# A change to a kernel

A Trainium2 kernel in Tile for eight cores. Each change is traced through the code before it is run; then its result is given, and at the end why.

## The inputs

From the reference program:

~~~python
D_MODEL = 2048
BATCH = 1
SEQ = 512
DEPTH = 1
CHUNK = 64
Q_BLOCK = 128
D_MIX = D_MODEL
HGRN_WIDTH = D_MIX // 2
HGRN_DK = 128
HGRN_HEADS = HGRN_WIDTH // HGRN_DK
HGRN_DV = HGRN_WIDTH // HGRN_HEADS
FOX_WIDTH = D_MIX - HGRN_WIDTH
FOX_HEAD_DIM = 128
FOX_HEADS = FOX_WIDTH // FOX_HEAD_DIM
D_FF = ((8 * D_MODEL // 3 + 255) // 256) * 256
CONV_WIDTH = 3
EPS = 1e-6
FOX_GATE_BIAS_OFFSET = 2.0
IN_SIZES = (HGRN_HEADS * HGRN_DK, HGRN_HEADS * HGRN_DK, HGRN_WIDTH, HGRN_WIDTH,
            FOX_WIDTH, FOX_WIDTH, FOX_WIDTH, FOX_HEADS)
D_IN = sum(IN_SIZES)
kernel_name = "hymba_hgrn2_fox_convffn_block"
_drawn_inputs = setup_float32
def setup_float32(seed: int = 0) -> dict:
    key = jax.random.key(0)
    ks = jax.random.split(key, 16)
    nrm = lambda k, shape, s: jax.random.normal(k, shape, jnp.float32) * s
    return {
        'x': nrm(ks[0], (BATCH, SEQ, D_MODEL), 1.0),
        'norm1_gain': 1.0 + nrm(ks[1], (DEPTH, D_MODEL), 0.02),
        'w_in': nrm(ks[2], (DEPTH, D_MODEL, D_IN), D_MODEL ** -0.5),
        'hgrn_lb_param': nrm(ks[3], (DEPTH + 1, HGRN_HEADS * HGRN_DK), 0.5),
        'hgrn_norm_gain': 1.0 + nrm(ks[4], (DEPTH, HGRN_DV), 0.02),
        'fox_gate_bias': FOX_GATE_BIAS_OFFSET + nrm(ks[5], (DEPTH, FOX_HEADS), 0.1),
        'w_out': nrm(ks[6], (DEPTH, D_MIX, D_MODEL), D_MIX ** -0.5),
        'norm2_gain': 1.0 + nrm(ks[7], (DEPTH, D_MODEL), 0.02),
        'w_ffn_gate': nrm(ks[8], (DEPTH, D_MODEL, D_FF), D_MODEL ** -0.5),
        'w_ffn_up': nrm(ks[9], (DEPTH, D_MODEL, D_FF), D_MODEL ** -0.5),
        'ffn_conv_w': nrm(ks[10], (DEPTH, CONV_WIDTH, D_FF), CONV_WIDTH ** -0.5),
        'ffn_conv_b': nrm(ks[11], (DEPTH, D_FF), 0.02),
        'w_ffn_down': nrm(ks[12], (DEPTH, D_FF, D_MODEL), D_FF ** -0.5),
        'final_norm_gain': 1.0 + nrm(ks[13], (D_MODEL,), 0.02),
    }
def setup_float32(seed=0):
    import zlib
    import numpy as np
    out = dict(_drawn_inputs(seed))
    spreads = {}
    factors = {'norm1_gain': 2.73,
     'hgrn_norm_gain': 6.597,
     'fox_gate_bias': 3.868,
     'norm2_gain': 4.107,
     'ffn_conv_b': 6.111,
     'final_norm_gain': 2.776}
    for name, (base, spread) in spreads.items():
        noise = np.random.default_rng([zlib.crc32(name.encode()), seed]).standard_normal(out[name].shape)
        drawn = base * np.exp(spread * noise) if base else spread * noise
        out[name] = __import__('jax').numpy.asarray(drawn.astype(out[name].dtype))
    for name, factor in factors.items():
        out[name] = (out[name] * factor).astype(out[name].dtype)
    return out
def setup_inputs():
    return {k: jnp.asarray(v).astype(jnp.bfloat16) for k, v in setup_float32(0).items()}
~~~

## The kernel

This version passes the check below. Parts that the changes do not touch are left out, as marked.

~~~python
from concourse import mybir
import concourse.bass as bass
BF = mybir.dt.bfloat16
F32 = mybir.dt.float32
Alu = mybir.AluOpType
Act = mybir.ActivationFunctionType
AX = mybir.AxisListType
GROUPS = [list(range(8))]
EPS = 1e-6
BIG = float(2 ** 60)
def input_shard_spec():
    S = ("core_a", "core_b", "hbm")
    return {
        "hgrn_lb_param": (None, S),
        "fox_gate_bias": (None, S),
        "w_out": (None, None, S),
        "norm2_gain": (None, S),
        "w_ffn_gate": (None, None, S),
        "w_ffn_up": (None, None, S),
        "ffn_conv_w": (None, None, S),
        "ffn_conv_b": (None, S),
        "w_ffn_down": (None, None, S),
        "final_norm_gain": (S,),
    }
def kernel(tc, ins, outs):
    nc = tc.nc
    pe, dve, act, pool, sp = nc.tensor, nc.vector, nc.scalar, nc.gpsimd, nc.sync
    out = outs[0]
    pid = nc.sync.partition_id()
    blk, par = pid // 2, pid % 2
# ... lines 31 to 33 left out
    with main_stack:
        cst = main_stack.enter_context(tc.sbuf_pool(name="cst", bufs=1))
        wp = main_stack.enter_context(tc.sbuf_pool(name="wp", bufs=1))
        sc = main_stack.enter_context(tc.sbuf_pool(name="sc", bufs=1))
        ps_stack = ExitStack()
        psE = ps_stack.enter_context(tc.psum_pool(name="psE", bufs=1))
        early = early_stack.enter_context(tc.sbuf_pool(name="early", bufs=1))
        PSB = {"pj": 3, "hgA": 1, "hgB": 1, "po": 1, "ps": 1, "pv": 1}
        def bank(tag, name):
            return psE.tile([128, 512], F32, name=name, tag=tag, bufs=PSB[tag])
        def bankh(tag, name):
            return psE.tile([128, 1024], BF, name=name, tag=tag, bufs=PSB[tag])
        def big(name):
            return psA.tile([128, 512], F32, name=name, tag="big", bufs=5)
        def small(name):
            return psA.tile([128, 512], F32, name=name, tag="small", bufs=3)
        ident = cst.tile([128, 128], BF, name="ident")
        identf = cst.tile([128, 128], F32, name="identf")
        onesf = cst.tile([128, 128], F32, name="onesf")
        onesb = cst.tile([128, 128], BF, name="onesb")
        nto = cst.tile([128, 256], BF, name="nto")
        negm = cst.tile([128, 128], BF, name="negm")
        hmask = cst.tile([128, 128], BF, name="hmask")
        rmask = cst.tile([128, 512], F32, name="rmask")
        epst = cst.tile([128, 1], F32, name="epst")
# ... lines 59 to 76 left out
        prm1 = cst.tile([8, 128], BF, name="prm1")
        prm2 = cst.tile([8, 128], BF, name="prm2")
        convr = cst.tile([4, 704], BF, name="convr")
        fbias = cst.tile([128, 1], BF, name="fbias")
        fgain = cst.tile([128, 256], BF, name="fgain")
        act.preload_act_table_set("natural_log_exp_and_others")
        def load_params():
            sp.dma_start(out=prm1[:],
                         in_=ins["norm1_gain"][0, bass.ds(par * 1024, 1024)].rearrange("(k p) -> k p", p=128))
            act.dma_start(out=prm2[2:4, :], in_=ins["hgrn_lb_param"][:, :])
            act.dma_start(out=prm2[4:5, :], in_=ins["hgrn_norm_gain"][:, :])
            act.dma_start(out=prm2[0:2, :], in_=ins["norm2_gain"][0].rearrange("(k p) -> k p", p=128))
            with nc.allow_non_contiguous_dma("scalar broadcast"):
                act.dma_start(out=fbias[:], in_=ins["fox_gate_bias"][0].partition_broadcast(128))
        x = ins["x"][0]
        w_in = ins["w_in"][0]
        xs = early.tile([128, 2048], BF, name="xs")
        hsend = [early.tile([128, 512], BF, name="hsend%d" % q) for q in range(2)]
        hT = [early.tile([128, 8, 512], BF, name="hT%d" % q) for q in range(2)]
        recv1 = [early.tile([128, 8, 512], BF, name="recv1_%d" % h) for h in range(2)]
        recv2 = [wp.tile([128, 8, 516], BF, name="recv2_%d" % h) for h in range(2)]
        OFF = {"qa": 0, "f": 1024, "ia": 2048, "g": 3072, "qb": 4096, "kb": 5120, "vb": 6144, "fb": 7168}
        wt = {c: early.tile([128, 16, 128], BF, name="w_" + c) for c in ("f", "qa", "kb", "qb", "g")}
        wia = early.tile([128, 16, 129], BF, name="wia")
        wvb = early.tile([128, 16, 128], BF, name="wvb")
        w_out_sb = early.tile([128, 16, 256], BF, name="w_out_sb")
        xo = early.tile([128, 4, 256], BF, name="xo")
        def load_w(dst, c, n=128):
            idx = bass.ds(pid + OFF[c], 1) if n == 1 else bass.ds(pid * 128 + OFF[c], 128)
            return sp.dma_start(out=dst, in_=w_in[:, idx].rearrange("(k p) f -> p k f", p=128))
        def load_wq(dst, c, ko, q):
            k0 = 8 * ko + 4 * q
            return sp.dma_start(out=dst[:, k0:k0 + 4, :], in_=w_in[128 * k0:128 * k0 + 512, bass.ds(
                pid * 128 + OFF[c], 128)].rearrange("(k p) f -> p k f", p=128))
        for q in range(2):
            sp.dma_start(out=xs[:, 1024 * q:1024 * q + 1024],
                         in_=x[bass.ds(blk * 128, 128), bass.ds(par * 1024 if q == 0 else 1024 - par * 1024, 1024)])
        load_params()
        load_w(wt["f"][:], "f")
        for ko in range(2):
            load_wq(wt["qa"], "qa", ko, 0)
        with nc.allow_non_contiguous_dma("gate column"):
            load_w(wia[:, :, 128:129], "fb", 1)
        def load_attn(after):
            loads = [load_wq(wt["qa"], "qa", ko, 1) for ko in range(2)] + [load_w(wia[:, :, 0:128], "ia")]
            loads.append(sp.dma_start(out=convr[0:3, :], in_=ins["ffn_conv_w"][0]))
            loads.append(sp.dma_start(out=convr[3:4, :], in_=ins["ffn_conv_b"][:, :]))
            loads.append(load_w(wt["kb"][:], "kb"))
            loads.append(load_w(wt["qb"][:], "qb"))
            loads.append(load_w(wt["g"][:], "g"))
            loads.append(load_w(wvb[:], "vb"))
            for q in range(2):
                loads.append(sp.dma_start(
                    out=w_out_sb[:, 8 * q:8 * q + 8, :],
                    in_=ins["w_out"][0, 1024 * q:1024 * q + 1024].rearrange("(k p) f -> p k f", p=128)))
            loads.append(sp.dma_start(out=xo[:], in_=x[:, bass.ds(pid * 256, 256)].rearrange("(b p) f -> p b f", p=128)))
            loads.append(sp.dma_start(out=wgu[:, :, 0:64], in_=g_in[:, :, 640:704]))
            loads.append(sp.dma_start(out=wgu[:, :, 64:128], in_=u_in[:, :, 640:704]))
            for k0 in (0, 8):
                loads.append(sp.dma_start(out=wg[:, k0:k0 + 8, 0:256], in_=g_in[:, k0:k0 + 8, 0:256]))
                loads.append(sp.dma_start(out=wu[:, k0:k0 + 8, 0:256], in_=u_in[:, k0:k0 + 8, 0:256]))
            pace(loads, after)
        def load_mid(after):
            loads = [sp.dma_start(out=wg[:, 0:8, 256:640], in_=g_in[:, 0:8, 256:640]),
                     sp.dma_start(out=wu[:, 0:8, 256:640], in_=u_in[:, 0:8, 256:640])]
            pace(loads, after)
        def pace(loads, after):
            dep = mybir.DependencyInfo(mybir.DependencyClass.Sync, mybir.DependencyReason.DATA)
            for ld in loads:
                tc.add_manual_dep(ld.ins, after.ins.name, dep, reason="keep the exchange ahead of the loads")
        wg = wp.tile([128, 16, 640], BF, name="wg")
        wu = wp.tile([128, 16, 640], BF, name="wu")
        wgu = wp.tile([128, 16, 128], BF, name="wgu")
        wdt = wp.tile([128, 4, 256], BF, name="wdt")
        g_in = ins["w_ffn_gate"][0].rearrange("(k p) f -> p k f", p=128)
        u_in = ins["w_ffn_up"][0].rearrange("(k p) f -> p k f", p=128)
        d_in = ins["w_ffn_down"][0]
        def load_rest(after):
            loads = []
            loads.append(sp.dma_start(out=wg[:, 8:16, 256:640], in_=g_in[:, 8:16, 256:640]))
            loads.append(sp.dma_start(out=wu[:, 8:16, 256:640], in_=u_in[:, 8:16, 256:640]))
            for par in range(2):
                loads.append(sp.dma_start(out=wdt[64 * par:64 * par + 64, :, :],
                                          in_=d_in.rearrange("(a two q) f -> two q a f", two=2, q=704)[par, 640:704]))
            loads.append(sp.dma_start(out=fgain[:], in_=ins["final_norm_gain"][:].partition_broadcast(128)))
            pace(loads, after)
        def load_wd(r):
            return sp.dma_start(out=wd[:, r], in_=d_in[r * 704:r * 704 + 640, :].rearrange("(j p) f -> p j f", p=128))
        kT = cst.tile([128, 512], BF, name="kT")
        vtm = cst.tile([128, 4, 256], BF, name="vtm")
        negc = cst.tile([128, 512], F32, name="negc")
        zf = cst.tile([128, 4], F32, name="zf")
        x1T = cst.tile([128, 2, 512], BF, name="x1T")
        aT = cst.tile([128, 6, 514], BF, name="aT")
        rs2b = [cst.tile([128, 256], F32, name="rs2b%d" % h) for h in range(2)]
        send1 = [cst.tile([128, 512], BF, name="send1_%d" % h) for h in range(2)]
        send2 = [cst.tile([128, 516], BF, name="send2_%d" % h) for h in range(2)]
        send3 = [cst.tile([128, 6, 256], BF, name="send3_%d" % h) for h in range(2)]
        send4 = [cst.tile([128, 258 if b < 3 else 130], BF, name="send4_%d" % b) for b in range(5)]
        prmc = cst.tile([128, 24], F32, name="prmc")
        gain1 = prmc[:, 0:16]
        gain2 = prmc[:, 16:18]
        ngain = prmc[:, 20:21]
        fbf = cst.tile([128, 1], F32, name="fbf")
        lbt = cst.tile([128, 8], F32, name="lbt")
        lb2 = cst.tile([128, 2], F32, name="lb2")
        lb, oml = lb2[:, 0:1], lb2[:, 1:2]
        convc = cst.tile([128, 6, 4], F32, name="convc")
        def prep_gain1():
            pp = bankh("ps", "pp1")
            pe.transpose(pp[:, 0:8], prm1[:], ident[0:8, 0:8])
            dve.tensor_copy(prmc[:, 0:8], pp[:, 0:8])
# ... lines 189 to 203 left out
        def prep_conv():
            convp = small("convp")[:].bitcast(BF)
            for j in range(6):
                n = 128 if j < 5 else 64
                pe.transpose(convp[0:n, 4 * j:4 * j + 4], convr[:, 128 * j:128 * j + n], ident[0:4, 0:4])
            dve.tensor_copy(convc[:, 0:5, :], convp[:, 0:20].rearrange("p (j c) -> p j c", c=4))
            dve.tensor_copy(convc[0:64, 5, :], convp[0:64, 20:24])
        def rstd_cols(dst, src, n):
            lnv = sc.tile([128, 2], F32, name="lnv", tag="lnv", bufs=2)
            act.activation(lnv[:], src, Act.Ln, bias=epst[:], scale=1.0 / n)
            act.activation(dst, lnv[:], Act.Exp, scale=-0.5)
        def diag(cols):
            dgs = []
            for i in range(2):
                dg = sc.tile([128, 128], F32, name="dg", tag="dg", bufs=2)
                dve.tensor_scalar(out=dg[:], in0=identf[:], scalar1=cols[:, i:i + 1], scalar2=None, op0=Alu.mult)
                dgs.append(dg)
            return dgs
        LATE = ("ur", "t", "fe", "fs", "jk")
        def t32(tag, bufs=1):
            return (sc if tag in LATE else early).tile([128, 256], F32, name=tag, tag=tag, bufs=bufs)
        def t16(tag, bufs=1):
            return (sc if tag in LATE else early).tile([128, 256], BF, name=tag, tag=tag, bufs=bufs)
        SCALE = 128.0 ** -0.5
        flags = set()
        sides = []
        st = {}
        ctl = {"live": 0, "S": None}
        def step_sides():
            for g in list(sides):
                try:
                    next(g)
                except StopIteration:
                    sides.remove(g)
        def idle(n):
            for _ in range(n):
                yield
        def until(*names):
            while not all(n in flags for n in names):
                yield
        def softsig(e, z):
            act.activation(e[:], z, Act.Exp, scale=-1.0)
            yield
            dve.tensor_scalar(out=e[:], in0=e[:], scalar1=BIG, scalar2=1.0, op0=Alu.min, op1=Alu.add)
            yield
            act.activation(e[:], e[:], Act.Ln)
            act.activation(e[:], e[:], Act.Exp, scale=-1.0)
            yield
        def bank_pj(name, half=False):
            while ctl["live"] >= 3:
                step_sides()
            ctl["live"] += 1
            return bankh("pj", name) if half else bank("pj", name)
        def pre_norm():
            ss = sc.tile([128, 5], F32, name="ss", tag="ss")
            junk = w_out_sb[:].rearrange("p k f -> p (k f)")
            act.activation(junk[:, 0:1024], xs[:, 0:1024], Act.Square,
                           accum_out=ss[:, 0:1])
            dve.tensor_tensor_reduce(out=junk[:, 1024:1664],
                                     in0=xs[:, 1024:1664], in1=xs[:, 1024:1664], scale=1.0, scalar=0.0,
                                     op0=Alu.mult, op1=Alu.add, accum_out=ss[:, 1:2])
            act.activation(junk[:, 1664:2048], xs[:, 1664:2048], Act.Square, accum_out=ss[:, 2:3])
            dve.tensor_reduce(out=ss[:, 3:4], in_=ss[:, 0:3], axis=AX.X, op=Alu.add)
            act.activation(ss[:, 4:5], ss[:, 3:4], Act.Ln, bias=epst[:], scale=1.0 / 2048.0)
            rs = sc.tile([128, 1], F32, name="rs1", tag="rs1")
            act.activation(rs[:], ss[:, 4:5], Act.Exp, scale=-0.5)
            dg = sc.tile([128, 2, 128], BF, name="dgx", tag="dgx")
            dve.tensor_scalar(out=dg[:, 0, :], in0=identf[:], scalar1=rs[:], scalar2=None, op0=Alu.mult)
            dve.scalar_tensor_tensor(out=dg[:, 1, :], in0=identf[:], scalar=rs[:], in1=dg[:, 0, :],
                                     op0=Alu.mult, op1=Alu.subtract)
            for q in range(2):
                p = bank("pj", "xt")
                for e in range(2):
                    for kk in range(4):
                        k = 4 * q + kk
                        pe.matmul(p[:, 128 * kk:128 * kk + 128], lhsT=xs[:, 128 * k:128 * k + 128], rhs=dg[:, e, :],
                                  start=(kk == 0 and e == 0), stop=(e == 1), skip_group_check=True)
                last = dve.tensor_tensor(out=hsend[q][:].rearrange("p (k t) -> p k t", k=4),
                                         in0=p[:].rearrange("p (k t) -> p k t", k=4),
                                         in1=gain1[:, 4 * q:4 * q + 4].unsqueeze(2).to_broadcast([128, 4, 128]),
                                         op=Alu.mult)
                gather(hT[q], hsend[q], q)
            return last
        def keep_warm(n):
            p = bank("ps", "warm")
            for _ in range(n):
                pe.matmul(p[:], lhsT=ident[:], rhs=xs[:, 0:512], start=True, stop=True)
        def hTk(k, t0, t1):
            q, kk = (k % 8) // 4, k % 4
            v = hT[q][:].rearrange("p (b two) (k t) -> p two k b t", two=2, k=4)[:, k // 8, kk]
            if t1 - t0 == 128:
                return v[:, t0 // 128, :]
            return v[:, t0 // 128:t1 // 128, :]
        KORD = [0, 1, 2, 3, 8, 9, 10, 11, 4, 5, 6, 7, 12, 13, 14, 15]
        def mm_fm(p, c, t0, t1, k0, k1, done):
            n = t1 - t0
            for i in range(k0, k1):
                k = KORD[i]
                pe.matmul(p[:, 0:n], lhsT=wt[c][:, k, :], rhs=hTk(k, t0, t1), start=(i == 0), stop=(i == 15))
                if (i + 1) % (1024 // n) == 0:
                    if i == 15:
                        st[done] = p
                        flags.add(done)
                    step_sides()
        def proj_fm(c):
            mm_fm(bank_pj("p_" + c), c, 0, 512, 0, 16, c)
        def proj_g(h):
            mm_fm(bank_pj("p_g"), "g", 256 * h, 256 * h + 256, 0, 16, "g%d" % h)
        def proj_tm(c, h):
            n = 129 if c == "ia" else 128
            w = wia if c == "ia" else wvb
            for b in (2 * h, 2 * h + 1):
                spare = c == "ia" and b % 2 == 0
                p = bank("pv", "p_ia") if spare else bank_pj("p_" + c)
                for k in range(16):
                    pe.matmul(p[:, 0:n], lhsT=hTk(k, 128 * b, 128 * b + 128), rhs=w[:, k, :],
                              start=(k == 0), stop=(k == 15))
                    if k == 7:
                        step_sides()
                o = 0 if c == "ia" else 128
                act.copy(vtm[:, b, o:o + 128], p[:, 0:128])
                if c == "ia":
                    dve.tensor_scalar(out=zf[:, b:b + 1], in0=p[:, 128:129], scalar1=fbf[:], scalar2=None,
                                      op0=Alu.add)
                ctl["live"] -= 0 if spare else 1
                if b % 2:
                    flags.add("%s%d" % (c, h))
                step_sides()
        def chain_hg():
            yield from until("f")
            z = early.tile([128, 512], F32, name="z")
            yield from softsig(z, st["f"][:])
            ctl["live"] -= 1
            yield
            f = early.tile([128, 512], F32, name="f")
            dve.tensor_scalar(out=f[:], in0=z[:], scalar1=oml, scalar2=lb, op0=Alu.mult, op1=Alu.add)
            yield
            act.activation(z[:], f[:], Act.Ln)
            yield
            b = early.tile([128, 512], F32, name="b")
            dve.tensor_tensor_scan(out=b[:], data0=rmask[:], data1=z[:], initial=0.0, op0=Alu.mult, op1=Alu.add)
            dve.tensor_scalar(out=f[:], in0=f[:], scalar1=-1.0, scalar2=1.0, op0=Alu.mult, op1=Alu.add)
            yield from idle(2)
            eb = early.tile([128, 512], F32, name="eb")
            act.activation(z[:], b[:], Act.Exp, scale=-1.0)
            act.activation(eb[:], b[:], Act.Exp)
            yield
            yield
            kd = early.tile([128, 512], BF, name="kd")
            dve.tensor_tensor(out=kd[:], in0=f[:], in1=z[:], op=Alu.mult)
            yield from until("qa")
            qd = early.tile([128, 512], BF, name="qd")
            dve.scalar_tensor_tensor(out=qd[:], in0=st["qa"][:], scalar=SCALE, in1=eb[:], op0=Alu.mult, op1=Alu.mult)
            ctl["live"] -= 1
            yield
            ke = early.tile([128, 512], BF, name="ke")
            eb8 = eb[:].rearrange("p (n c) -> p n c", c=64)
            dve.tensor_tensor(out=ke[:].rearrange("p (n c) -> p n c", c=64),
                              in0=kd[:].rearrange("p (n c) -> p n c", c=64),
                              in1=eb8[:, :, 63:64].to_broadcast([128, 8, 64]), op=Alu.mult)
            yield from idle(7)
            for h in range(2):
                hgA = bank("hgA", "hgA")
                hgB = bank("hgB", "hgB")
                pkv = hgB[:].bitcast(BF)
                for i in range(2):
# ... lines 370 to 397 left out
                for n in range(4):
                    S = ctl["S"]
# ... lines 400 to 403 left out
                    S2 = early.tile([128, 128], BF, name="S", tag="S", bufs=3)
                    u = pus[n % 2][:, 128 * (n // 2):128 * (n // 2) + 128]
                    if S is None:
                        dve.tensor_copy(S2[:], u)
                    else:
                        dve.scalar_tensor_tensor(out=S2[:], in0=S[:], scalar=eb[:, c0 + 63:c0 + 64], in1=u,
                                                 op0=Alu.mult, op1=Alu.add)
                    ctl["S"] = S2
                    yield from idle(1 + h)
                flags.add("S%d" % h)
                sides.append(chain_on(h, po))
        def chain_on(h, po):
            osq = t16("osq")
            act.activation(osq[:], po[:, 0:256], Act.Square)
            yield
            yield
            pe.matmul(po[:, 256:512], lhsT=onesb[:], rhs=osq[:], start=True, stop=True, skip_group_check=True)
            yield
            ro = t32("ro", 2)
            act.activation(ro[:], po[:, 256:512], Act.Ln, bias=epst[:], scale=1.0 / 128.0)
            act.activation(ro[:], ro[:], Act.Exp, scale=-0.5)
            yield
            dve.tensor_tensor(out=ro[:], in0=po[:, 0:256], in1=ro[:], op=Alu.mult)
            st["on%d" % h] = ro
            flags.add("hg%d" % h)
        def chain_fc(h):
            yield from until("ia%d" % h, *(["fc0"] if h else []))
            yield
            zz = zf[:, 2 * h:2 * h + 2]
            la = sc.tile([128, 2], F32, name="la", tag="la")
            lm = sc.tile([128, 2], F32, name="lm", tag="lm")
            dve.tensor_scalar(out=lm[:], in0=zz, scalar1=0.0, scalar2=None, op0=Alu.min)
            dve.scalar_tensor_tensor(out=la[:], in0=lm[:], scalar=2.0, in1=zz, op0=Alu.mult, op1=Alu.subtract)
            yield
            act.activation(la[:], la[:], Act.Exp)
            act.activation(la[:], la[:], Act.Ln, bias=1.0)
            yield
            lhi = sc.tile([128, 2], BF, name="lhi", tag="lhi")
            lhf = sc.tile([128, 2], F32, name="lhf", tag="lhf")
            dve.tensor_tensor(out=lm[:], in0=lm[:], in1=la[:], op=Alu.subtract)
            dve.tensor_copy(lhi[:], lm[:])
            dve.tensor_copy(lhf[:], lhi[:])
            dve.tensor_tensor(out=lm[:], in0=lm[:], in1=lhf[:], op=Alu.subtract)
            yield
            lfb = early.tile([128, 2, 2, 128], BF, name="lfb", tag="lfb")
            for i in range(2):
                dve.tensor_scalar(out=lfb[:, i, 0, :], in0=onesb[:], scalar1=lhf[:, i:i + 1], scalar2=None, op0=Alu.mult)
                dve.tensor_scalar(out=lfb[:, i, 1, :], in0=onesb[:], scalar1=lm[:, i:i + 1], scalar2=None, op0=Alu.mult)
                yield
            yield from idle(3)
            pc = bank("ps", "pc")
            for q in range(2):
                pe.matmul(pc[:, 0:256], lhsT=lfb[:, 0, q, :], rhs=nto[:], start=(q == 0), stop=False,
                          skip_group_check=True)
            for q in range(2):
                pe.matmul(pc[:, 128:256], lhsT=lfb[:, 1, q, :], rhs=nto[:, 0:128], start=False, stop=(q == 1),
                          skip_group_check=True)
            if h == 0:
                dve.tensor_copy(negc[:, 0:256], pc[:, 0:256])
            else:
                dve.tensor_scalar(out=negc[:, 256:512], in0=pc[:, 0:256], scalar1=negc[:, 255:256], scalar2=None,
                                  op0=Alu.add)
            yield
            flags.add("fc%d" % h)
        def chain_fk():
            yield from until("kb")
            act.copy(kT[:], st["kb"][:])
            ctl["live"] -= 1
            flags.add("kT")
        def chain_fq():
            yield from until("qb")
            qT = early.tile([128, 512], BF, name="qT")
            act.activation(qT[:], st["qb"][:], Act.Copy, scale=SCALE)
            ctl["live"] -= 1
            st["qT"] = qT
            flags.add("qT")
        def chain_fx():
            cur = {}
            for t in range(5):
                if t < 4:
                    yield from until("qT", "kT", "fc%d" % (t // 2))
                    if t == 0:
                        yield
                    K = 128 * (t + 1)
# ... lines 488 to 493 left out
                if t < 4:
                    s = early.tile([128, 512], F32, name="s", tag="s", bufs=2)
                    mx = sc.tile([128, 4], F32, name="mx", tag="mx", bufs=4)
# ... lines 497 to 500 left out
                if t > 0:
                    _, mp = cur[t - 1]
                    P = xs[:, 512 * t - 512:512 * t - 512 + 128 * t]
# ... lines 504 to 510 left out
        def chain_pv(h):
# ... lines 512 to 516 left out
            for i in range(2):
# ... lines 518 to 523 left out
                if h:
                    yield
                    PT = early.tile([128, 512], BF, name="PT", tag="PT", bufs=2)
# ... lines 527 to 529 left out
            if h == 0:
                PT = early.tile([128, 512], BF, name="PT", tag="PT", bufs=2)
# ... lines 532 to 536 left out
            for i in range(2):
                bq = 2 * h + i
                for j in range(bq + 1):
                    pe.matmul(pvs[i][:, 256 + 128 * i:384 + 128 * i], lhsT=vtm[:, j, 128:256],
                              rhs=PTs[i][:, 128 * j:128 * j + 128], start=(j == 0), stop=(j == bq),
                              skip_group_check=True)
            yield
            if h:
                dve.tensor_copy(send1[h][:, 384:512], pvs[1][:, 384:512])
                act.copy(send1[h][:, 256:384], pvs[0][:, 256:384])
            else:
                act.copy(send1[h][:, 256:512], pvs[0][:, 256:512])
            flags.add("pv%d" % h)
        def chain_g(h):
            yield from until("g%d" % h)
            zg = st["g%d" % h]
            sgg = t32("sgg", 2)
            yield from softsig(sgg, zg[:, 0:256])
            dve.scalar_tensor_tensor(out=sgg[:], in0=zg[:, 0:256], scalar=ngain, in1=sgg[:], op0=Alu.mult, op1=Alu.mult)
            ctl["live"] -= 1
            yield from until("hg%d" % h)
            dve.tensor_tensor(out=send1[h][:, 0:256], in0=st["on%d" % h][:], in1=sgg[:], op=Alu.mult)
            yield from until("pv%d" % h)
            gather(recv1[h], send1[h], 2 + h)
        def carry(dst, src):
            return dve.tensor_scalar(out=dst.bitcast(mybir.dt.uint32), in0=src.bitcast(mybir.dt.uint32),
                                     scalar1=0xFFFFFF7F, scalar2=None, op0=Alu.bitwise_and)
        def stage_w(h, mid=None):
            sq = early.tile([128, 512], BF, name="sq", tag="PT", bufs=2)
# ... lines 566 to 585 left out
            def finish():
                pq = small("pss")
                for i in range(2):
                    for m in range(2):
                        pe.matmul(pq[:, i:i + 1], lhsT=sq[:, 256 * m + 128 * i:256 * m + 128 * i + 128],
                                  rhs=onesb[:, 0:1], start=(m == 0), stop=(m == 1), skip_group_check=True)
                last = carry(send2[h][:, 512:516], pq[:, 0:2])
                gather(recv2[h], send2[h], 4 + h)
                if h == 0:
                    load_mid(last)
                return last
            return finish
        def norm2_a(h):
            tot = sc.tile([128, 2], F32, name="tot", tag="tot", bufs=2)
            dve.tensor_reduce(out=tot[:], in_=recv2[h][:, :, 512:516].bitcast(F32).rearrange("p r i -> p i r"),
                              axis=AX.X, op=Alu.add)
            rc = sc.tile([128, 2], F32, name="rc", tag="rc", bufs=2)
            rstd_cols(rc[:], tot[:], 2048.0)
            return diag(rc)
        def norm2_b(h, dgs):
            p = small("bc")
            for i in range(2):
                pe.matmul(p[:, 128 * i:128 * i + 128], lhsT=onesf[:], rhs=dgs[i][:], start=True, stop=True)
            act.copy(rs2b[h][:], p[:, 0:256])
# ... lines 610 to 648 left out
        PIECES = [(5,), (0, 1), (2, 3), (4,)]
# ... lines 650 to 652 left out
        with tc.collective(replica_groups=GROUPS, shared_outs=[t[:] for t in hT + recv1 + recv2], sems=6) as cc:
            def gather(dst, src, i):
                n = cc.remote_dma_broadcast_einops(dst[:], src[:], remote_sem=cc.sems[i], repeat="R p f -> S p R f")
                cc.wait_inc(cc.sems[i], n, acquire=[dst[:]])
            prep_gain1()
            load_attn(pre_norm())
# ... lines 659 to 661 left out
            dve.memset(aT[:, :, 0:2], 0.0)
            pf, pqa = bank_pj("p_f"), bank_pj("p_qa")
            sides.append(chain_hg())
            mm_fm(pf, "f", 0, 512, 0, 8, "f")
            mm_fm(pqa, "qa", 0, 512, 0, 8, "qa")
            mm_fm(pf, "f", 0, 512, 8, 16, "f")
            mm_fm(pqa, "qa", 0, 512, 8, 16, "qa")
            sides.append(chain_fc(0))
            proj_tm("ia", 0)
            proj_tm("ia", 1)
            sides.append(chain_fc(1))
            sides.append(chain_fk())
            proj_fm("kb")
            sides.append(chain_fq())
            sides.append(chain_fx())
            proj_fm("qb")
            sides.append(chain_pv(0))
            sides.append(chain_pv(1))
            for h in range(2):
                sides.append(chain_g(h))
                proj_g(h)
                proj_tm("vb", h)
            n = 0
            while sides:
                step_sides()
                n += 1
                assert n < 1000, flags
            ps_stack.close()
            psA = main_stack.enter_context(tc.psum_pool(name="psA", bufs=1, reuse_waits="tile"))
# ... lines 691 to 694 left out
            def hook():
                ctl["carry1"] = fin1()
                load_rest(ctl["carry1"])
                rcs[0] = norm2_a(0)
# ... lines 699 to 701 left out
        wd = late.tile([128, 8, 5, 256], BF, name="wd")
        pace([load_wd(r) for r in range(8)], ctl["carry1"])
        recv3 = [[late.tile([128, 8, 256 * len(pc)], BF, name="recv3_%d_%d" % (h, i)) for i, pc in enumerate(PIECES)]
                 for h in range(2)]
        recv4 = [late.tile([128, 8, 258 if b < 3 else 130], BF, name="recv4_%d" % b) for b in range(5)]
        tails = [late.tile([128, 4, 256], BF, name="tail%d" % h) for h in range(2)]
        with tc.collective(replica_groups=GROUPS,
                           shared_outs=[t[:] for t in recv3[0] + recv3[1] + recv4], sems=13) as cc:
            def ffn(h, after):
                for i, pc in enumerate(PIECES):
                    for j in pc:
# ... lines 713 to 722 left out
                    n = cc.remote_dma_broadcast_einops(dst, src, remote_sem=sem, repeat="R p f -> S p R f")
                    cc.wait_inc(sem, n, acquire=[dst])
            def tail_copy(h):
                v = recv3[h][0][0:64].rearrange("p (a two) t -> p two a t", two=2)
                for q in range(2):
                    dve.tensor_copy(tails[h][64 * q:64 * q + 64], v[:, q])
            def down(b):
                h, i = b // 2, b % 2
                p = big("pd")
                for m in range(2):
                    pe.matmul(p[:, 128 * m:128 * m + 128], lhsT=x1T[:, m, 128 * b:128 * b + 128], rhs=ident[:],
                              start=(m == 0), stop=False, skip_group_check=True)
                down_acc(p[:, 0:256], h, i, 0, 256)
                return p
            def down_acc(p, h, i, c0, c1):
                for a in range(4):
                    pe.matmul(p, lhsT=tails[h][:, a, 128 * i:128 * i + 128], rhs=wdt[:, a, c0:c1],
                              start=False, stop=False, skip_group_check=True)
                for q in (1, 2, 3):
                    for jj, j in enumerate(PIECES[q]):
                        for r in range(8):
                            pe.matmul(p, lhsT=recv3[h][q][:, r, 256 * jj + 128 * i:256 * jj + 128 * i + 128],
                                      rhs=wd[:, r, j, c0:c1], start=False, stop=(j == 4 and r == 7),
                                      skip_group_check=True)
            def send_out(b, dst, src):
                sem = cc.sems[8 + b]
                n = cc.remote_dma_broadcast_einops(dst[:], src[:], remote_sem=sem, repeat="R p f -> S p R f")
                cc.wait_inc(sem, n, acquire=[dst[:]])
            def final_a(b, p):
                jk = t16("jk")
                fss = sc.tile([128, 1], F32, name="fss", tag="fss", bufs=2)
                act.activation(jk[:], p[:, 0:256], Act.Square, accum_out=fss[:])
                dve.tensor_tensor(out=send4[b][:, 0:256], in0=p[:, 0:256], in1=fgain[:], op=Alu.mult)
                last = carry(send4[b][:, 256:258], fss[:])
                send_out(b, recv4[b], send4[b])
                return last
            def last_block():
                b = 3
                jk = t16("jk")
                for m in range(2):
# ... lines 763 to 767 left out
                    fss = sc.tile([128, 1], F32, name="fss", tag="fss", bufs=2)
# ... lines 769 to 775 left out
                fs = sc.tile([128, 4], F32, name="fs4", tag="fs4")
# ... lines 777 to 781 left out
                rs = sc.tile([128, 1], F32, name="frs", tag="frs", bufs=2)
                act.activation(rs[:], fs[:, 3:4], Act.Exp, scale=-0.5)
                o = late.tile([128, 2048], BF, name="o", tag="o", bufs=2)
                ov = o[:].rearrange("p (r f) -> p r f", r=8)
                def scaled(eng, m, r0, r1):
                    dst, src = ov[:, r0:r1, 128 * m:128 * m + 128], recv4[b + m][:, r0:r1, 0:128]
                    if eng is act:
                        act.activation(dst, src, Act.Copy, scale=rs[:])
                    else:
                        eng.tensor_scalar(out=dst, in0=src, scalar1=rs[:], scalar2=None, op0=Alu.mult)
# ... lines 792 to 798 left out
            def final_b(b):
                tot = sc.tile([128, 2], F32, name="ftot", tag="ftot", bufs=2)
# ... lines 801 to 803 left out
                rs = sc.tile([128, 1], F32, name="frs", tag="frs", bufs=2)
                act.activation(rs[:], tot[:, 1:2], Act.Exp, scale=-0.5)
                o = late.tile([128, 2048], BF, name="o", tag="o", bufs=2)
# ... lines 807 to 811 left out
            def n2a():
                rcs[1] = norm2_a(1)
# ... lines 814 to 824 left out
~~~

## The check

Each version is built for the chip and then run in the instruction-level simulator with its race detector on. The run must end, and the outputs must be finite and agree with the reference within bounds. A version can fail by a data race, a semaphore race, a deadlock, NaN or inf, wrong values, a read of memory that it has not written, or a refusal by the build. The simulator fills memory that was never written with NaN and refuses most reads of bytes that still belong to an earlier tile. Tile gives a tile its slot at its first write; tiles of one tag take their slots in the order in which the code first writes them, while other ready work may be reordered; a deadlock over slots is found when the kernel is built.

## Change 1, to the kernel above

~~~diff
--- before.py
+++ after.py
@@ -91,8 +91,8 @@
         x = ins["x"][0]
         w_in = ins["w_in"][0]
         xs = early.tile([128, 2048], BF, name="xs")
-        hsend = [early.tile([128, 512], BF, name="hsend%d" % q) for q in range(2)]
-        hT = [early.tile([128, 8, 512], BF, name="hT%d" % q) for q in range(2)]
+        hsend = [early.tile([128, 512 + 2 * q], BF, name="hsend%d" % q) for q in range(2)]
+        hT = [early.tile([128, 8, 512 + 2 * q], BF, name="hT%d" % q) for q in range(2)]
         recv1 = [early.tile([128, 8, 512], BF, name="recv1_%d" % h) for h in range(2)]
         recv2 = [wp.tile([128, 8, 516], BF, name="recv2_%d" % h) for h in range(2)]
         OFF = {"qa": 0, "f": 1024, "ia": 2048, "g": 3072, "qb": 4096, "kb": 5120, "vb": 6144, "fb": 7168}
@@ -104,21 +104,24 @@
         def load_w(dst, c, n=128):
             idx = bass.ds(pid + OFF[c], 1) if n == 1 else bass.ds(pid * 128 + OFF[c], 128)
             return sp.dma_start(out=dst, in_=w_in[:, idx].rearrange("(k p) f -> p k f", p=128))
-        def load_wq(dst, c, ko, q):
-            k0 = 8 * ko + 4 * q
-            return sp.dma_start(out=dst[:, k0:k0 + 4, :], in_=w_in[128 * k0:128 * k0 + 512, bass.ds(
+        def load_wk(dst, c, k0, n):
+            return sp.dma_start(out=dst[:, k0:k0 + n, 0:128], in_=w_in[128 * k0:128 * (k0 + n), bass.ds(
                 pid * 128 + OFF[c], 128)].rearrange("(k p) f -> p k f", p=128))
         for q in range(2):
-            sp.dma_start(out=xs[:, 1024 * q:1024 * q + 1024],
-                         in_=x[bass.ds(blk * 128, 128), bass.ds(par * 1024 if q == 0 else 1024 - par * 1024, 1024)])
+            sp.dma_start(out=xs[:, 512 * q:512 * q + 512],
+                         in_=x[bass.ds(blk * 128, 128), bass.ds(par * 1024 + 512 * q, 512)])
         load_params()
-        load_w(wt["f"][:], "f")
-        for ko in range(2):
-            load_wq(wt["qa"], "qa", ko, 0)
-        with nc.allow_non_contiguous_dma("gate column"):
-            load_w(wia[:, :, 128:129], "fb", 1)
+        for c in ("f", "qa"):
+            for k in (0, 8):
+                load_wk(wt[c], c, k, 4)
+        def load_f2(after):
+            pace([load_wk(wt["f"], "f", k, 4) for k in (4, 12)], after)
         def load_attn(after):
-            loads = [load_wq(wt["qa"], "qa", ko, 1) for ko in range(2)] + [load_w(wia[:, :, 0:128], "ia")]
+            loads = [load_wk(wt["qa"], "qa", k, 4) for k in (4, 12)]
+            loads.append(load_wk(wia, "ia", 0, 8))
+            with nc.allow_non_contiguous_dma("gate column"):
+                loads.append(load_w(wia[:, :, 128:129], "fb", 1))
+            loads.append(load_wk(wia, "ia", 8, 8))
             loads.append(sp.dma_start(out=convr[0:3, :], in_=ins["ffn_conv_w"][0]))
             loads.append(sp.dma_start(out=convr[3:4, :], in_=ins["ffn_conv_b"][:, :]))
             loads.append(load_w(wt["kb"][:], "kb"))
@@ -162,6 +165,8 @@
             pace(loads, after)
         def load_wd(r):
             return sp.dma_start(out=wd[:, r], in_=d_in[r * 704:r * 704 + 640, :].rearrange("(j p) f -> p j f", p=128))
+        rsb = early.tile([128, 512], F32, name="rsb")
+        rcol = cst.tile([128, 4], F32, name="rcol")
         kT = cst.tile([128, 512], BF, name="kT")
         vtm = cst.tile([128, 4, 256], BF, name="vtm")
         negc = cst.tile([128, 512], F32, name="negc")
@@ -255,42 +260,55 @@
             ctl["live"] += 1
             return bankh("pj", name) if half else bank("pj", name)
         def pre_norm():
-            ss = sc.tile([128, 5], F32, name="ss", tag="ss")
+            ss = sc.tile([128, 4], F32, name="ss", tag="ss")
             junk = w_out_sb[:].rearrange("p k f -> p (k f)")
-            act.activation(junk[:, 0:1024], xs[:, 0:1024], Act.Square,
-                           accum_out=ss[:, 0:1])
-            dve.tensor_tensor_reduce(out=junk[:, 1024:1664],
-                                     in0=xs[:, 1024:1664], in1=xs[:, 1024:1664], scale=1.0, scalar=0.0,
-                                     op0=Alu.mult, op1=Alu.add, accum_out=ss[:, 1:2])
-            act.activation(junk[:, 1664:2048], xs[:, 1664:2048], Act.Square, accum_out=ss[:, 2:3])
-            dve.tensor_reduce(out=ss[:, 3:4], in_=ss[:, 0:3], axis=AX.X, op=Alu.add)
-            act.activation(ss[:, 4:5], ss[:, 3:4], Act.Ln, bias=epst[:], scale=1.0 / 2048.0)
-            rs = sc.tile([128, 1], F32, name="rs1", tag="rs1")
-            act.activation(rs[:], ss[:, 4:5], Act.Exp, scale=-0.5)
-            dg = sc.tile([128, 2, 128], BF, name="dgx", tag="dgx")
-            dve.tensor_scalar(out=dg[:, 0, :], in0=identf[:], scalar1=rs[:], scalar2=None, op0=Alu.mult)
-            dve.scalar_tensor_tensor(out=dg[:, 1, :], in0=identf[:], scalar=rs[:], in1=dg[:, 0, :],
-                                     op0=Alu.mult, op1=Alu.subtract)
             for q in range(2):
-                p = bank("pj", "xt")
-                for e in range(2):
-                    for kk in range(4):
-                        k = 4 * q + kk
-                        pe.matmul(p[:, 128 * kk:128 * kk + 128], lhsT=xs[:, 128 * k:128 * k + 128], rhs=dg[:, e, :],
-                                  start=(kk == 0 and e == 0), stop=(e == 1), skip_group_check=True)
-                last = dve.tensor_tensor(out=hsend[q][:].rearrange("p (k t) -> p k t", k=4),
-                                         in0=p[:].rearrange("p (k t) -> p k t", k=4),
-                                         in1=gain1[:, 4 * q:4 * q + 4].unsqueeze(2).to_broadcast([128, 4, 128]),
-                                         op=Alu.mult)
-                gather(hT[q], hsend[q], q)
+                c = slice(512 * q, 512 * q + 512)
+                act.activation(junk[:, c], xs[:, c], Act.Square, accum_out=ss[:, q:q + 1])
+            for q in range(2):
+                p = bankh("pj", "xt")
+                for kk in range(4):
+                    o = 512 * q + 128 * kk
+                    pe.transpose(p[:, 128 * kk:128 * kk + 128], xs[:, o:o + 128], ident[:])
+                first = dve.tensor_tensor(out=hsend[q][:, 0:512].rearrange("p (k t) -> p k t", k=4),
+                                          in0=p[:, 0:512].rearrange("p (k t) -> p k t", k=4),
+                                          in1=gain1[:, 4 * q:4 * q + 4].unsqueeze(2).to_broadcast([128, 4, 128]),
+                                          op=Alu.mult)
+                if q == 0:
+                    gather(hT[0], hsend[0], 0)
+                    load_f2(first)
+            dve.tensor_tensor(out=ss[:, 2:3], in0=ss[:, 0:1], in1=ss[:, 1:2], op=Alu.add)
+            last = carry(hsend[1][:, 512:514], ss[:, 2:3])
+            gather(hT[1], hsend[1], 1)
             return last
+        def token_rstd():
+            v = hT[1][:, :, 512:514].bitcast(F32).rearrange("p (b two) o -> p two b o", two=2)[:, :, :, 0]
+            sq = sc.tile([128, 12], F32, name="sqs", tag="sqs")
+            dve.tensor_tensor(out=sq[:, 0:4], in0=v[:, 0], in1=v[:, 1], op=Alu.add)
+            act.activation(sq[:, 4:8], sq[:, 0:4], Act.Ln, bias=epst[:], scale=1.0 / 2048.0)
+            act.activation(rcol[:], sq[:, 4:8], Act.Exp, scale=-0.5)
+            hi = sc.tile([128, 4], BF, name="rhi", tag="rhi")
+            dve.tensor_copy(hi[:], rcol[:])
+            dve.tensor_tensor(out=sq[:, 8:12], in0=rcol[:], in1=hi[:], op=Alu.subtract)
+            for e, r in ((0, hi), (1, sq[:, 8:12])):
+                rdg = early.tile([128, 512], BF, name="rdg", tag="PT", bufs=2)
+                st["rdg%d" % e] = rdg
+                dve.tensor_tensor(out=rdg[:].rearrange("p (b t) -> p b t", b=4),
+                                  in0=r[:, :].unsqueeze(2).to_broadcast([128, 4, 128]),
+                                  in1=ident[:].unsqueeze(1).to_broadcast([128, 4, 128]), op=Alu.mult)
+        def bcast_rstd():
+            p = bank("ps", "prs")
+            for e in range(2):
+                pe.matmul(p[:], lhsT=onesb[:], rhs=st["rdg%d" % e][:], start=(e == 0), stop=(e == 1))
+            act.copy(rsb[:], p[:])
+            flags.add("rs")
         def keep_warm(n):
             p = bank("ps", "warm")
             for _ in range(n):
                 pe.matmul(p[:], lhsT=ident[:], rhs=xs[:, 0:512], start=True, stop=True)
         def hTk(k, t0, t1):
             q, kk = (k % 8) // 4, k % 4
-            v = hT[q][:].rearrange("p (b two) (k t) -> p two k b t", two=2, k=4)[:, k // 8, kk]
+            v = hT[q][:, :, 0:512].rearrange("p (b two) (k t) -> p two k b t", two=2, k=4)[:, k // 8, kk]
             if t1 - t0 == 128:
                 return v[:, t0 // 128, :]
             return v[:, t0 // 128:t1 // 128, :]
@@ -309,31 +327,43 @@
             mm_fm(bank_pj("p_" + c), c, 0, 512, 0, 16, c)
         def proj_g(h):
             mm_fm(bank_pj("p_g"), "g", 256 * h, 256 * h + 256, 0, 16, "g%d" % h)
-        def proj_tm(c, h):
-            n = 129 if c == "ia" else 128
-            w = wia if c == "ia" else wvb
+        def proj_ia():
+            ctl["live"] += 1
+            ps = [bank("pv", "p_ia"), bank("pj", "p_ia2")]
+            for kh in range(2):
+                for b in range(4):
+                    p = ps[b // 2][:, 129 * (b % 2):129 * (b % 2) + 129]
+                    for k in range(8 * kh, 8 * kh + 8):
+                        pe.matmul(p, lhsT=hTk(k, 128 * b, 128 * b + 128), rhs=wia[:, k, :],
+                                  start=(k == 0 and b % 2 == 0), stop=(k == 15), skip_group_check=True)
+                    if kh:
+                        act.activation(vtm[:, b, 0:128], p[:, 0:128], Act.Copy, scale=rcol[:, b:b + 1])
+                        dve.tensor_scalar(out=zf[:, b:b + 1], in0=p[:, 128:129], scalar1=rcol[:, b:b + 1],
+                                          scalar2=fbf[:], op0=Alu.mult, op1=Alu.add)
+                        if b % 2:
+                            flags.add("ia%d" % (b // 2))
+                    step_sides()
+            ctl["live"] -= 1
+        def proj_vb(h):
             for b in (2 * h, 2 * h + 1):
-                spare = c == "ia" and b % 2 == 0
-                p = bank("pv", "p_ia") if spare else bank_pj("p_" + c)
+                p = bank_pj("p_vb")
                 for k in range(16):
-                    pe.matmul(p[:, 0:n], lhsT=hTk(k, 128 * b, 128 * b + 128), rhs=w[:, k, :],
+                    pe.matmul(p[:, 0:128], lhsT=hTk(k, 128 * b, 128 * b + 128), rhs=wvb[:, k, :],
                               start=(k == 0), stop=(k == 15))
                     if k == 7:
                         step_sides()
-                o = 0 if c == "ia" else 128
-                act.copy(vtm[:, b, o:o + 128], p[:, 0:128])
-                if c == "ia":
-                    dve.tensor_scalar(out=zf[:, b:b + 1], in0=p[:, 128:129], scalar1=fbf[:], scalar2=None,
-                                      op0=Alu.add)
-                ctl["live"] -= 0 if spare else 1
+                act.activation(vtm[:, b, 128:256], p[:, 0:128], Act.Copy, scale=rcol[:, b:b + 1])
+                ctl["live"] -= 1
                 if b % 2:
-                    flags.add("%s%d" % (c, h))
+                    flags.add("vb%d" % h)
                 step_sides()
         def chain_hg():
-            yield from until("f")
+            yield from until("f", "rs")
             z = early.tile([128, 512], F32, name="z")
-            yield from softsig(z, st["f"][:])
+            dve.tensor_tensor(out=z[:], in0=st["f"][:], in1=rsb[:], op=Alu.mult)
             ctl["live"] -= 1
+            yield
+            yield from softsig(z, z[:])
             yield
             f = early.tile([128, 512], F32, name="f")
             dve.tensor_scalar(out=f[:], in0=z[:], scalar1=oml, scalar2=lb, op0=Alu.mult, op1=Alu.add)
@@ -351,9 +381,11 @@
             yield
             kd = early.tile([128, 512], BF, name="kd")
             dve.tensor_tensor(out=kd[:], in0=f[:], in1=z[:], op=Alu.mult)
+            st["z"] = z
+            pool.tensor_tensor(out=f[:], in0=eb[:], in1=rsb[:], op=Alu.mult)
             yield from until("qa")
             qd = early.tile([128, 512], BF, name="qd")
-            dve.scalar_tensor_tensor(out=qd[:], in0=st["qa"][:], scalar=SCALE, in1=eb[:], op0=Alu.mult, op1=Alu.mult)
+            dve.scalar_tensor_tensor(out=qd[:], in0=st["qa"][:], scalar=SCALE, in1=f[:], op0=Alu.mult, op1=Alu.mult)
             ctl["live"] -= 1
             yield
             ke = early.tile([128, 512], BF, name="ke")
@@ -413,7 +445,7 @@
                 flags.add("S%d" % h)
                 sides.append(chain_on(h, po))
         def chain_on(h, po):
-            osq = t16("osq")
+            osq = t16("keT", 2)
             act.activation(osq[:], po[:, 0:256], Act.Square)
             yield
             yield
@@ -467,13 +499,13 @@
             flags.add("fc%d" % h)
         def chain_fk():
             yield from until("kb")
-            act.copy(kT[:], st["kb"][:])
+            dve.tensor_tensor(out=kT[:], in0=st["kb"][:], in1=rsb[:], op=Alu.mult)
             ctl["live"] -= 1
             flags.add("kT")
         def chain_fq():
             yield from until("qb")
             qT = early.tile([128, 512], BF, name="qT")
-            act.activation(qT[:], st["qb"][:], Act.Copy, scale=SCALE)
+            dve.scalar_tensor_tensor(out=qT[:], in0=st["qb"][:], scalar=SCALE, in1=rsb[:], op0=Alu.mult, op1=Alu.mult)
             ctl["live"] -= 1
             st["qT"] = qT
             flags.add("qT")
@@ -549,11 +581,13 @@
             flags.add("pv%d" % h)
         def chain_g(h):
             yield from until("g%d" % h)
-            zg = st["g%d" % h]
+            zg = st["z"][:, 256 * h:256 * h + 256]
+            dve.tensor_tensor(out=zg, in0=st["g%d" % h][:, 0:256], in1=rsb[:, 256 * h:256 * h + 256], op=Alu.mult)
+            ctl["live"] -= 1
+            yield
             sgg = t32("sgg", 2)
-            yield from softsig(sgg, zg[:, 0:256])
-            dve.scalar_tensor_tensor(out=sgg[:], in0=zg[:, 0:256], scalar=ngain, in1=sgg[:], op0=Alu.mult, op1=Alu.mult)
-            ctl["live"] -= 1
+            yield from softsig(sgg, zg)
+            dve.scalar_tensor_tensor(out=sgg[:], in0=zg, scalar=ngain, in1=sgg[:], op0=Alu.mult, op1=Alu.mult)
             yield from until("hg%d" % h)
             dve.tensor_tensor(out=send1[h][:, 0:256], in0=st["on%d" % h][:], in1=sgg[:], op=Alu.mult)
             yield from until("pv%d" % h)
@@ -664,12 +698,13 @@
             sides.append(chain_hg())
             mm_fm(pf, "f", 0, 512, 0, 8, "f")
             mm_fm(pqa, "qa", 0, 512, 0, 8, "qa")
+            token_rstd()
             mm_fm(pf, "f", 0, 512, 8, 16, "f")
+            bcast_rstd()
             mm_fm(pqa, "qa", 0, 512, 8, 16, "qa")
             sides.append(chain_fc(0))
-            proj_tm("ia", 0)
-            proj_tm("ia", 1)
             sides.append(chain_fc(1))
+            proj_ia()
             sides.append(chain_fk())
             proj_fm("kb")
             sides.append(chain_fq())
@@ -680,7 +715,7 @@
             for h in range(2):
                 sides.append(chain_g(h))
                 proj_g(h)
-                proj_tm("vb", h)
+                proj_vb(h)
             n = 0
             while sides:
                 step_sides()
~~~

### Trace

1. Hunks, in order.
   - `hsend[1]` and `hT[1]` grow from 512 to 514 columns.
   - `load_wq` becomes `load_wk`, `xs` loads only columns 0:1024, and loading of `wt["f"]` and `wia` is split and paced.
   - New tiles are `rsb` (early, 2048 B) and `rcol` (cst, 16 B).
   - `pre_norm` sends unnormalised x·gain plus a sum of squares.
   - `token_rstd` and `bcast_rstd` are new; they use tags `sqs`, `rhi`, `PT` and `ps`.
   - `hTk` slices 0:512.
   - `proj_tm` becomes `proj_ia` (one `pv` bank, one `pj` bank) and `proj_vb`.
   - `chain_hg`, `chain_fk`, `chain_fq` and `chain_g` multiply by `rsb`; `f` and `z` are reused.
   - `osq` moves to tag `keT`.
   - The calling order changes.

2. Loads. `xs[:, 512*q:512*q+512]` for q=0,1 takes x columns par·1024+512q, so columns 0:1024 hold the core's own half. Readers: Square over 0:512 and 512:1024, transposes at o=0..896, `keep_warm` 0:512. `chain_fx` names P slices 0:128, 512:768, 1024:1408, 1536:2048; its writes are left out. In the old version its P regions held x, not data for P, so P must already be written there.

   `wt["f"]` gets k 0–3 and 8–11 first, then 4–7 and 12–15 through `load_f2`. KORD positions 0–7 are k 0–3, 8–11, and 8–15 are the rest. `wt["qa"]` matches. `wia` gets 0:8, 8:16 and column 128: all 16×129 written.

3. `pre_norm` transposes. Output is a `bankh` bf16 tile, 2 KiB, input bf16: dtype equal, as the Trainium skill's PSUM page requires of transposes. Each has 128 columns starting on an even element, so the pairs-of-slots rule lands every element at its address. DVE reads bf16 from PSUM with one PSUM input; gain1 comes from SBUF. q=0 uses gain columns 0–3, q=1 uses 4–7, agreeing with prm1's order.

4. Does the sum travel intact? `ss[:, 2:3]` is fp32 [128,1]; `hsend[1][:, 512:514]` is 4 bytes at byte 1024, as uint32 [128,1]. The mask 0xFFFFFF7F clears bit 7, the lowest exponent bit of the low bf16, so that half is never NaN. The gather sends [128,514] into [128,8,514]. `hT[1][:, :, 512:514].bitcast(F32)` has row step 257 words, offset 256 and shape [128,8,1]. Sender r=2·blk+par, so `(b two)` gives v[:,0]+v[:,1], the two 1024-column halves of token block b. Tokens lie on partitions in both the sender's Square and this column. Dividing by 2048 is right.

5. Are both columns and data on the semaphore? Both are in one broadcast with `cc.sems[1]`, acquire `[dst[:]]`, so the DVE read follows the same wait as the PE reads. The source is written by two DVE instructions; Tile tracks both writes before the send. `hT[0]` goes on sem 0 unchanged.

6. Broadcast of the scale. rdg_e[p,b,t]=r_e[p,b]·ident[p,t]. `onesb`ᵀ times it gives r_e[t,b] at column 128b+t on every partition. e=0 starts, e=1 accumulates: hi plus lo, about 16 bits. 512 fp32 is one bank, tag `ps`. `r[:, :]` works for both the tile `hi` and the AP `sq[:, 8:12]`. Low-half input fp32 with bf16 ident is an ordinary DVE add/mul form.

   Slots of `PT`, bufs 2: rdg0, rdg1, then the PT tiles. Both rdg are released after the two matmuls, which depend on nothing later. No cycle appears. `ps` is then released by `act.copy(rsb[:], p[:])`, before `pc` needs it.

7. `rsb` before readers: `chain_hg` waits for flags "f" and "rs". "f" is set at the end of its second half, and `bcast_rstd` is emitted next, so the first read is traced after the write. `kb`, `qb` and `g` come later still. `rcol` is written in `token_rstd`, before `proj_ia`.

8. `proj_ia` banks. In ps[0], b=0 holds columns 0:129 and b=1 129:258. Only b=0, k=0 has start. It clears the bits of the whole 2 KiB bank on all four quadrants; b=1, k=0 follows in PE order, finds clear bits and overwrites columns 129:258, then adds. At kh=1 b=0 adds k 8–15: nothing cleared in between. b=2,3 repeat this in ps[1]. The Trainium skill's PSUM page allows exactly this for disjoint columns with one first_mm. ACT and DVE reading b=0 while PE returns to b=1 share a bank of one tile; Tile serialises same-bank accesses of two engines. No collision.

   `vtm` uses Copy with a [128,1] scale, a form already used by `scaled`. `zf` = p·rcol+fbf: both scalars fp32, [P,1], legal.

9. `live` by hand. pf, pqa: 2. After "rs", the first of four steps in the second qa half reads pf: 1. `proj_ia` makes it 2, with three `pj` slots; xt0 and xt1 are released by their DVE reads. At its end it drops by one. No count exceeds 3, and `bank_pj("p_kb")` has room.

10. Is `st["z"]` set before `chain_g` uses it? `chain_hg` steps from "rs": multiply 1; softsig 2–4; spare 5; f 6; Ln 7; scan and idle 8–9; exps 10; yield 11; kd and `st["z"]` 12. Four qa steps plus eight `proj_ia` steps reach 12, while g0 arrives after kb and qb, twenty steps later. "qa" is already set at step 12, so qd follows.

11. Reuse of z and f. `softsig(z, z[:])` is elementwise in place. z's last printed reader is kd; `chain_g(h)` then writes disjoint halves 0:256 and 256:512. `pool.tensor_tensor` overwrites f after kd read it, with all operands in SBUF, legal for GpSimd; Tile orders DVE read, Pool write, DVE read by qd. eb itself stays unscaled for `ke` and S, which is right: k takes no token scale here, since it comes from the gate. Lines 370–397 and 400–403 of `chain_hg` are left out; no guess is made on reads of f or z there.

12. Scale coverage: f, qa, ia, fb, kb, qb, g and vb, eight projections, each scaled exactly once. g is scaled into z before softsig and again read from z, not PSUM. Nothing doubled.

13. `osq` with tag `keT`, bufs 2. The other users are left out. osq's readers are one matmul on `po`, already held, so its release waits on nothing that needs a later keT. No printed cycle.

14. Space. Early gains 2048 B for rsb and about 20 B for exchange rows; it loses osq's 512 B, and sc loses dgx's 512 B plus small tiles. Net growth is about 1.1 KiB. Left-out tiles prevent a total; the pools are large, so this is the remaining uncertainty.

15. Weighing. No printed fault was found. The riskiest new access is the two interleaved groups per bank in `proj_ia`; `start=(k == 0 and b % 2 == 0)` closes it. Next is the fp32 sum inside `hT[1]`, closed by the index match in step 4 and the shared semaphore. The unknown space total and the hidden keT lines hold back certainty. A pass is forecast.

Verdict before the run: it passes the check (chance of passing: 82 in 100).

### Result

The version passed the check.

## Why change 1 passed

A near version read memory that it had not written, or went out of bounds:

~~~text
concourse.bass_interp.WorkerFailure: Worker process crashed during simulation: 1 (exit code 1), 2 (exit code 1), 3 (exit code 1), 4 (exit code 1), 5 (exit code 1), 6 (exit code 1), 7 (exit code 1), 8 (exit code 1)
Worker 1 raised RuntimeError: Attempt to read data for sbuf tensor rsb_174 (id: 42) accessed memory that's uninitialized
(The other workers' errors are in this exception's `raised`, and on stderr.)
~~~

From that version to this one:

~~~diff
--- before.py
+++ after.py
@@ -302,5 +302,5 @@
                 pe.matmul(p[:], lhsT=onesb[:], rhs=st["rdg%d" % e][:], start=(e == 0), stop=(e == 1))
             act.copy(rsb[:], p[:])
-            return p
+            flags.add("rs")
         def keep_warm(n):
             p = bank("ps", "warm")
@@ -359,5 +359,5 @@
                 step_sides()
         def chain_hg():
-            yield from until("f")
+            yield from until("f", "rs")
             z = early.tile([128, 512], F32, name="z")
             dve.tensor_tensor(out=z[:], in0=st["f"][:], in1=rsb[:], op=Alu.mult)
~~~

The most delicate new access is the first read of `rsb` in `chain_hg`: `dve.tensor_tensor(out=z[:], in0=st["f"][:], in1=rsb[:], op=Alu.mult)`. Tile orders a read after a write only if the write is traced first, and side chains are traced wherever `step_sides()` is called.

In the second f half, `mm_fm(pf, "f", 0, 512, 8, 16, "f")` steps at i = 9, 11, 13 and 15. At i == 15 it runs `flags.add(done)` and then `step_sides()` at once, still inside `mm_fm`. `bcast_rstd()` is called only afterwards, and its `act.copy(rsb[:], p[:])` is the only printed writer of `rsb`.

The near version's `yield from until("f")` therefore let the multiply be traced in that very step, before any writer existed. The message fits directly: it names `rsb_174` as uninitialized.

Here `until("f", "rs")` and `flags.add("rs")`, placed after the copy, move the read to the first step of the second qa half. The rule comes from the code's tracing order, and the message confirms it. The later readers in `chain_fk`, `chain_fq`, `chain_g` and the Pool multiply are all traced after the copy.

In `proj_ia`, `start=(k == 0 and b % 2 == 0)` gives each bank a single clear, so the second group overwrites its own columns and neither partial sum is lost.

On a chip. No chip run of this version is shown, and a pass in the simulator leaves that open.

The trace in hindsight. Step 7 decided it: "f" is set at the end of the second half, `bcast_rstd` follows, and the wait on "rs" puts the read after the write. It did not mention the `step_sides()` inside `mm_fm` that makes the flag necessary, and step 15 ranked the `proj_ia` groups as riskier.

Step 14 is false in "about 20 B for exchange rows": `hsend[1]` gains 4 B and `hT[1]` 8 × 2 × 2 = 32 B, 36 B together. It is also false that `sc` loses small tiles on balance: `rs1` and one column of `ss` go, 8 B, but `sqs` and `rhi` come, 48 + 8 = 56 B. Its net of about 1.1 KiB holds.

Steps 2, 11 and 13 rested partly on left-out lines (P, readers of `f` and `z`, tag `keT`), and step 14 on a guess that space sufficed. The pass settles these for the build and the simulator.

To carry over. When a side chain gains a read of a newly computed tile, check that the flag releasing that read is set after the tile's write is traced, including for a `step_sides()` that runs immediately after an earlier flag is set.
